# A change to a kernel

A Trainium2 kernel in Tile. Each change is traced through the code before it is run; then its result is given, and at the end why.

## The inputs

From the reference program:

~~~python
D_MODEL = 2048
BATCH = 1
SEQ = 256
DEPTH = 2
GRID_W = 64
N_BRANCH = 4
BRANCH_W = D_MODEL // N_BRANCH
SHORT_CONV = 3
HEAD_DIM = 64
N_Q_HEADS = BRANCH_W // HEAD_DIM
N_KV_HEADS = 2
KV_W = N_KV_HEADS * HEAD_DIM
Q_BLOCK = 128
ROPE_THETA = 10000.0
RWKV_N = 64
RWKV_H = BRANCH_W // RWKV_N
DECAY_LORA = 96
ICLR_LORA = 96
LONG_CONV = 31
RMS_EPS = 1e-6
GN_EPS = 64e-5
LN_EPS = 1e-5
SPLIT_SIZES = (
    BRANCH_W, BRANCH_W, BRANCH_W, BRANCH_W,
    BRANCH_W, KV_W, KV_W, BRANCH_W,
    BRANCH_W, BRANCH_W, BRANCH_W, BRANCH_W,
    BRANCH_W, BRANCH_W, BRANCH_W,
    N_BRANCH * D_MODEL,
)
P_IN = 13 * BRANCH_W + 2 * KV_W + N_BRANCH * D_MODEL
kernel_name = "bidir_parallel_hybrid_conv_gqa_rwkv7_conformer"
_first_inputs = setup_inputs
_narrow_inputs = setup_inputs
~~~

The reference program's inputs, by name, type and shape:

~~~text
x: float32 [1, 256, 2048]
norm_g: float32 [2, 2048]
w_in: float32 [2, 2048, 15104]
b_gate: float32 [2, 4, 2048]
conv_a_w: float32 [2, 3, 512]
q_norm_g: float32 [2, 64]
k_norm_g: float32 [2, 64]
w0: float32 [2, 2, 512]
w_lora_a: float32 [2, 2, 2048, 96]
w_lora_b: float32 [2, 2, 96, 512]
a0: float32 [2, 2, 512]
a_lora_a: float32 [2, 2, 2048, 96]
a_lora_b: float32 [2, 2, 96, 512]
mu_rkv: float32 [2, 2, 3, 512]
k_k: float32 [2, 512]
k_a: float32 [2, 512]
r_k: float32 [2, 8, 64]
gn_g: float32 [2, 512]
gn_b: float32 [2, 512]
dw_w: float32 [2, 31, 512]
dw_b: float32 [2, 512]
ln_g: float32 [2, 512]
ln_b: float32 [2, 512]
w_branch: float32 [2, 4, 512, 2048]
w_out: float32 [2, 2048, 2048]
final_norm_g: float32 [2048]
~~~

## The kernel

This version passes the check below. Parts that the changes do not touch are left out, as marked.

~~~python
import math
from contextlib import ExitStack, contextmanager
import numpy as np
import concourse.bass as bass
import concourse.tile as tile
from concourse import mybir
from concourse._compat import with_exitstack
F32 = mybir.dt.float32
F32R = mybir.dt.float32r
AF = mybir.ActivationFunctionType
ALU = mybir.AluOpType
AX = mybir.AxisListType
PSUM = bass.MemoryType.PSUM
DRAM = bass.MemoryType.DRAM
P = 128
D = 2048
S = 256
DEPTH = 2
W = 512
KT = D // P
NT = W // P
CH = 64
NCH = S // CH
LORA = 96
DECAY = math.exp(-0.5)
PAR = {}
# ... lines 27 to 32 left out
NPAR = _n
CST = {}
# ... lines 35 to 40 left out
NCST = _n
NKEEP = CST["bdones"]
C_A, C_B, C_C, C_D = 0, 2048, 2048 + 1280, 2048 + 1280 + 2048
C_G = 13 * W + 256
# ... lines 45 to 52 left out
    def hp(base, i):
        return [base + i * 64 + j for j in range(64)] + [base + (i + 4) * 64 + j for j in range(64)]
# ... lines 55 to 68 left out
TILES = tile_order()
SP, DVE, ACT = mybir.EngineType.SP, mybir.EngineType.DVE, mybir.EngineType.Activation
BR_ORDER = (0, 1, 3, 2)
def stream_order():
    t = lambda *names: [("B",) + x[:2] for n in names for x in TILES if x[0] in n]
    m = lambda br: [("M", br, g) for g in range(8)]
    return ([("L", j, 0) for j in range(3)] + t(("c_k", "c_r", "c_v"), ("k", "v"),
                                                ("q", "b_z", "a_cg", "a_x", "a_bg", "a_z"), ("d_gate", "d_val"))
            + [x for y in zip(m(0), m(1)) for x in y] + t(("d_z",)) + m(3) + t(("c_z",)) + m(2) + [("O", 0, g) for g in range(8)])
STREAM = stream_order()
NCHUNK = sum({"L": 2, "B": 2, "M": 5, "O": 4}[x[0]] for x in STREAM)
class Arena:
    U = 32
    def __init__(self, ap, words):
        self.ap, self.n = ap, words // self.U
        self.when = np.zeros(self.n)
        self.used = np.zeros(self.n, bool)
        self.live = {}
        self.peak = 0
    def get(self, words, keep=False, take=True, now=0.0):
        m = -(-words // self.U)
        best = None
        i = 0
        while i < self.n:
            if self.used[i]:
                i += 1
                continue
            e = i
            while e < self.n and not self.used[e]:
                e += 1
            if e - i >= m:
# ... lines 100 to 104 left out
        if best is None:
            if not take:
                return False
            raise MemoryError(f"arena: {words} words asked, {(~self.used).sum() * self.U} free, live "
                              + str(sorted(v[1] * self.U for v in self.live.values())))
        j = best[1]
        if not take:
            return True
        self.used[j:j + m] = True
        self.peak = max(self.peak, int(self.used.sum()) * self.U * 4)
        return j, m
    def free(self):
        return int((~self.used).sum()) * self.U
    def put(self, j, m, when):
        self.used[j:j + m] = False
        self.when[j:j + m] = when
class Side:
    def __init__(self, gen, at, lead):
        self.gen, self.at, self.lead, self.alive = gen, at, lead, True
        self.due = self.want = self.net = 0
        self.purse = self
class Engine:
    def __init__(self, k, name):
        self.k, self.name, self.real = k, name, getattr(k.tc.nc, name)
    def __getattr__(self, op):
        f = getattr(self.real, op)
        def call(out, *args, **kw):
# ... lines 132 to 147 left out
            else:
# ... lines 149 to 151 left out
                if self.name in k.clk:
                    start = max(k.clk[self.name], k.now)
                    k.clk[self.name] = start + cost
                    if k.rushing:
                        start = k.next[self.name] = max(k.next[self.name], k.now + k.BUSY)
                        k.next[self.name] += cost
# ... lines 158 to 163 left out
    def __init__(self, k):
        for n in ("tensor", "vector", "scalar", "gpsimd", "sync"):
            setattr(self, n, Engine(k, n))
class Kern:
    AHEAD = 3
    FAR = 1
    INFL = 1.05
    RAW = 9
    BUSY = 1.2
    SLACK = 0.4
    OVER = 1.5
    MM = -1.0
    RUN = 1056
    MC = -0.7
    PM = -1.5
    HP = -2.5
    LN = -3.6
    LEAD = 1.7
    TWAIT = 24.0
    XSTEP = 1.0
    PARTS = 1
    LATE = 3.0
    LEAD_A = 2.0
    LEAD_B = 1.8
    LEAD_D = 1.4
    TAP = 1.0
    DMA = 2.5
    SLABS = 9
    ARENA = (32 + 474 + 32 + 8 - 8 + 16 - 64 + 128 + 16 + 6 - 88 - 16 - 8 - 16 - 32 * FAR - 32 * PARTS - 16) * 32
    def __init__(self, ctx, tc, io):
        self.tc, self.io = tc, io
        self.now = self.due = self.landed = 0.0
        self.clk = {"vector": 0.0, "scalar": 0.0}
        self.ring = [0.0] * 4
        self.rushing = False
        self.next = dict(self.clk)
        self.nc = Clocked(self)
        pool = lambda name, space=None: ctx.enter_context(
            tc.tile_pool(name=name, bufs=1, space=space) if space else tc.tile_pool(name=name, bufs=1))
        self.cst = pool("cst")
        self.wp = pool("wp")
        self.sp = pool("sp")
        self.ps = pool("ps", PSUM)
        self.dr = pool("dr", DRAM)
        self.n = 0
        self.side = []
        self.cur = None
        self.arena = Arena(self.cst.tile([P, self.ARENA], F32, name="arena"), self.ARENA)
    def a(self, shape, keep=False):
        words = int(np.prod(shape[1:]))
        if self.cur is None:
            t = self.now
            while not self.arena.get(words, keep, False) and self.now < t + 50:
                self.now += 0.2
                self.pump()
        j, m = self.arena.get(words, keep, now=self.now)
        purse = self.cur.purse if self.cur else None
        if purse:
            purse.net += m * Arena.U
        ap = self.arena.ap[:, j * Arena.U:j * Arena.U + words]
        if len(shape) > 2:
            names = "abcd"[:len(shape) - 1]
            ap = ap.rearrange(f"p ({' '.join(names)}) -> p {' '.join(names)}",
                              **{k: v for k, v in zip(names, shape[1:])})
        self.arena.live[id(ap)] = (ap, m, purse, j)
        return ap
    def room(self, words):
        e = self.cur
        e.want, e.net = 0, 0
        while (self.arena.free() < words + 640 + sum(max(0, x.want - x.net) for x in self.side)
               or not self.arena.get(min(words, self.RUN), take=False)):
            yield 0.4
        e.want = words
    def f(self, *aps):
        for ap in aps:
            _, m, purse, j = self.arena.live.pop(id(ap))
            self.arena.put(j, m, max(self.now, self.due, self.landed + 3.0, *self.clk.values()) + self.OVER)
            if purse:
                purse.net -= m * Arena.U
    def slab(self, shape, dt=F32):
        self.n += 1
        return self.sp.tile(shape, dt, tag="slab", bufs=self.SLABS, name=f"slab_{self.n}")
    def scratch(self, shape):
        self.n += 1
        return self.dr.tile(shape, F32, name=f"scratch_{self.n}")
    def a1(self):
        return self.a([P, S])
    def psum(self, tag, bufs):
        self.n += 1
        return self.ps.tile([P, 512], F32, tag=tag, bufs=bufs, name=f"{tag}_{self.n}")
    def pside(self):
        self.ring = self.ring[1:] + [self.now + 1.5]
        return self.psum("sd", 4)
    def add(self, gen, lead=None):
        e = Side(gen, self.now, lead or self.LEAD)
        if self.cur:
            e.purse = self.cur.purse
        self.side.append(e)
        return e
    @contextmanager
    def rush(self):
        self.rushing = True
        with self.tc.high_priority():
            yield
        self.rushing = False
    def step(self, e):
        self.due = max(self.now, e.due)
        self.landed = 0.0
        self.cur = e
        c = next(e.gen, None)
        self.cur = None
        e.due = max(self.due, self.landed)
        if c is None:
            e.alive = False
            self.side.remove(e)
        else:
            e.at = self.now + c if c > 0 else e.due - c if c < 0 else e.due + self.SLACK
    def pump(self):
        for e in list(self.side):
            if e.at <= self.now and max(self.clk.values()) - self.now < e.lead and self.ring[-3] <= self.now:
                self.step(e)
    def drain(self, e):
        t = self.now
        e.lead = max(e.lead, self.LATE)
        while e.alive:
            if self.now > t + 300:
                raise RuntimeError(f"{e.gen.__name__} is stuck: {self.arena.free()} words free, "
                                   f"{[(x.gen.__name__, x.want, x.net, x.at) for x in self.side]}")
            self.now += 0.2
            self.pump()
    def consts(self):
        nc = self.nc
        self.c = self.cst.tile([P, NKEEP], F32, name="consts")
        k = lambda n, w: self.c[:, CST[n]:CST[n] + w]
        self.ident, self.ones = k("ident", P), k("ones", P)
        self.cos, self.sin = k("cos", S), k("sin", S)
        self.mlow, self.mup, self.scan, self.i64 = k("mlow", CH), k("mup", CH), k("scan", S), k("i64", CH)
        self.cen = k("cen", P)
        self.par = []
        for l in range(DEPTH):
            t = self.cst.tile([P, NPAR], F32, name=f"par{l}")
            self.par.append(t)
        e = self.cst.tile([P, 4], F32, name="eps")
        for i, v in enumerate((1e-6, 64e-5, 1e-5)):
            nc.gpsimd.memset(e[:, i:i + 1], v)
        self.e_rms, self.e_gn, self.e_ln = (e[:, i:i + 1] for i in range(3))
        def zeros(name, shape):
            t = self.cst.tile(shape, F32, name=name)
            nc.gpsimd.memset(t, 0.0)
            return t
        self.bd = {n: [zeros(f"bd{n}{i}", [P, *shape]) for i in range(m)] for n, m, shape in
                   (("T", 1, (NT * NCH, P)), ("X", 1, (NT * NCH, 32)), ("K", 1, (NCH, P)), ("E", 2, (4, 2, P)), ("M", 2, (2, P)), ("R", 2, (2, P)))}
        self.kz = zeros("kz", [P, 2, S])
        self.bdS = [zeros(f"bdS{i}", [P, P]) for i in range(4)]
        self.nS = 0
        self.rd = self.cst.tile([P, NT, NCH, CH], F32, name="rd")
    def pc(self, name, i=0):
        o = PAR[name] + i
        return self.par[self.l][:, o:o + 1]
    def stream(self):
        for l in range(DEPTH):
            for j in range(NCHUNK):
                yield self.io["w"][l, j]
    def wtile(self, tag, bufs, dt=F32):
        self.n += 1
        return self.wp.tile([P, 1024], dt, tag=tag, bufs=bufs, name=f"{tag}_{self.n}")
    def load(self):
        src = next(self.src, None)
        if src is None:
            return False
        raw = self.wtile("raw", 3 + self.FAR)
        with self.tc.high_priority():
            self.nc.sync.dma_start(raw, src)
        self.raws.append(raw)
        return True
    def fetch(self):
        nc = self.nc
        while len(self.raws) < 1 + self.FAR and self.load():
            pass
        if not self.raws:
            return False
        raw = self.raws.pop(0)
        hi = self.wtile("hi", 3, F32R)
        with self.tc.high_priority():
            nc.scalar.activation(hi, raw, AF.Copy)
        self.ready.append([hi, None, raw])
# ... lines 350 to 352 left out
    def low(self, w):
        if w[1] is None:
            w[1] = self.wtile("lo", 2, F32R)
            with self.tc.high_priority():
                self.nc.vector.tensor_tensor(w[1], w[2], w[0].bitcast(F32), ALU.subtract)
    def chunk(self):
        while len(self.ready) < self.AHEAD and self.fetch():
            pass
        w = self.ready.pop(0)
        self.low(w)
        if self.ready:
            self.low(self.ready[0])
        return w[:2]
    def passes(self, o, w, xs, first, last):
        nc = self.nc
        hi, lo = w
        for i, (c, x) in enumerate(xs):
            nc.tensor.matmul(o, hi[:, c * P:(c + 1) * P], x[:, 0, :], start=first and i == 0, stop=False)
            nc.tensor.matmul(o, hi[:, c * P:(c + 1) * P], x[:, 1, :], start=False, stop=False)
            self.pump()
        for i, (c, x) in enumerate(xs):
            nc.tensor.matmul(o, lo[:, c * P:(c + 1) * P], x[:, 0, :], start=False, stop=last and i == len(xs) - 1)
            self.pump()
    def wide(self, o, w, xs, first, last):
        nc = self.nc
        hi, lo = w
        for i, (c, x) in enumerate(xs):
            nc.tensor.matmul(o, hi[:, c * P:(c + 1) * P], x, start=first and i == 0, stop=False)
            self.pump()
        for i, (c, x) in enumerate(xs):
            nc.tensor.matmul(o[:, 0], lo[:, c * P:(c + 1) * P], x[:, 0, :], start=False, stop=last and i == len(xs) - 1)
            self.pump()
    def tile_b(self, src):
        self.tiles += 1
        o = self.psum(*(("mb", 1) if self.tiles == 4 else ("mg", 3))).rearrange("p (a t) -> p a t", a=2)
        for j in range(2):
            w = self.chunk()
            self.wide(o, w, [(k % 8, src[k // 4][:, k % 4]) for k in range(j * 8, j * 8 + 8)], j == 0, j == 1)
        return o
    def tile_branch(self, y):
        ps = self.psum("mb", 1)
        w = self.chunk()
        for j in range(2):
            self.passes(ps[:, j * S:(j + 1) * S], w, [(j * NT + k, y[:, k]) for k in range(NT)], True, True)
        return ps.rearrange("p (j t) -> p j t", j=2)
    def whole(self, out, ps):
        nc = self.nc
        with self.tc.high_priority():
            nc.scalar.activation(out, ps[:, 1], AF.Copy)
            nc.vector.tensor_tensor(out, ps[:, 0], out, ALU.add)
        return out
    def operand(self):
        return self.slab([P, 4, 2, S], F32R)
    def split(self, hi, lo, src, scale=1.0):
        nc = self.nc
        nc.scalar.activation(hi, src, AF.Copy, scale=scale)
        nc.vector.scalar_tensor_tensor(lo, src, scale, hi.bitcast(F32), ALU.mult, ALU.subtract)
    def new_rstd(self, sums):
        self.rbc = self.a([P, S], True)
        self.rsqrt(sums, 1.0 / D, self.e_rms, self.rbc)
    def first_x(self):
        nc = self.nc
        self.l = 0
        self.rstd = None
        self.xT = [self.operand() for _ in range(4)]
        self.xs = [self.a([P, 4, S], True) for _ in range(4)]
        with self.tc.high_priority(), self.tc.manual_schedule(engines={SP, ACT, DVE}):
            nc.scalar.preload_act_table_set("natural_log")
            self.load()
            nc.sync.dma_start(self.par[0], self.io["par"][0])
            for g in range(4):
                nc.sync.dma_start(self.xs[g], self.io["xT"][:, 4 * g:4 * g + 4, :])
                if g == 1:
                    self.load()
            self.load()
            nc.sync.dma_start(self.c, self.io["cst"][:, :NKEEP])
            self.load()
            nc.sync.dma_start(self.par[1], self.io["par"][1])
            self.fetch()
            sq = None
            for g, xt in enumerate(self.xs):
                for j in range(4):
                    self.split(self.xT[g][:, j, 0, :], self.xT[g][:, j, 1, :], xt[:, j], self.pc("norm_g", 4 * g + j))
                if g == 1:
                    self.fetch()
            for g, xt in enumerate(self.xs):
                s = self.a([P, 4, S])
                nc.scalar.activation(s, xt, AF.Square)
                if g == 0:
                    sq = s
                    self.fetch()
                else:
                    nc.vector.tensor_tensor(sq, sq, s, ALU.add)
                    self.f(s)
            nc.vector.tensor_tensor(sq[:, 0:2], sq[:, 0:2], sq[:, 2:4], ALU.add)
            nc.vector.tensor_tensor(sq[:, 0], sq[:, 0], sq[:, 1], ALU.add)
            sums = self.pside()[:, :S]
            nc.tensor.matmul(sums, self.ones, sq[:, 0], start=True, stop=True)
            self.new_rstd(sums)
            self.f(sq)
    def late_rstd(self, sq):
        yield 5.0
        sums = self.pside()[:, :S]
        self.nc.tensor.matmul(sums, self.ones, sq[:, 0], start=True, stop=True)
        self.new_rstd(sums)
        self.f(sq)
    def normalise(self, h):
        nc = self.nc
        while self.rstd and self.rstd.alive:
            yield 0.3
        for x in self.xs:
# ... lines 464 to 476 left out
    def evac(self, out, ps):
        self.whole(out, ps)
        if self.raw and self.rstd:
            self.drain(self.rstd)
        if self.raw:
            self.nc.vector.tensor_tensor(out, out, self.rbc, ALU.mult)
    def silu2(self, z):
        nc = self.nc
        s, y = self.a([P, S], True), self.a1()
        self.whole(y, z)
        nc.scalar.activation(s, y, AF.Tanh, scale=0.5)
        nc.vector.scalar_tensor_tensor(s, s, 1.0, y, ALU.add, ALU.mult)
        self.f(y)
        return s
    def finish(self, ys, i, y):
        self.split(ys[:, i, 0, :], ys[:, i, 1, :], y)
    def rsqrt(self, ps, scale, eps, out, made=None):
        nc = self.nc
        def after(i, prev, kind):
            self.tc.add_manual_dep(i.ins, prev.ins.name, mybir.DependencyInfo(kind, mybir.DependencyReason.DATA),
                                   reason="tables")
            return i
        sync, order = mybir.DependencyClass.Sync, mybir.DependencyClass.NoSync
        with self.tc.high_priority():
            if made:
                i = after(nc.scalar.preload_act_table_set("natural_log"), made, sync)
            ln = nc.scalar.activation(out, ps, AF.Ln, scale=scale, bias=eps)
            if made:
                after(ln, i, order)
            i = after(nc.scalar.preload_act_table_set("exp_and_others"), ln, order)
            after(nc.scalar.activation(out, out, AF.Exp, scale=-0.5), i, order)
    def branch_a(self, ys, i, u, bg, z):
        nc = self.nc
        yield from self.room(256)
        y = self.a1()
        w = [self.pc("conv_a", j * NT + i) for j in range(3)]
        nc.vector.tensor_scalar(y, u[:, 0:S], w[0], None, ALU.mult)
        nc.vector.scalar_tensor_tensor(y, u[:, 1:S + 1], w[1], y, ALU.mult, ALU.add)
        nc.vector.scalar_tensor_tensor(y, u[:, 2:S + 2], w[2], y, ALU.mult, ALU.add)
        self.f(u)
        yield 0.9
        nc.vector.tensor_tensor(y, y, bg, ALU.mult)
        nc.vector.tensor_tensor(y, y, z, ALU.mult)
        self.finish(ys, i, y)
        self.f(bg, z, y)
        yield 1.1
    def parts(self, x):
        self.n += 1
        n = int(np.prod(x.shape[1:]))
        t = self.wp.tile([P, 2, 512], F32R, tag="part", bufs=self.PARTS, name=f"part_{self.n}")
        hi, lo = t[:, 0, :n], t[:, 1, :n]
        view = lambda a: a.rearrange("p (a t) -> p a t", a=x.shape[1]) if len(x.shape) > 2 else a
        self.nc.scalar.activation(view(hi), x, AF.Copy)
        self.nc.vector.tensor_tensor(view(lo), x, view(hi).bitcast(F32), ALU.subtract)
        return hi, lo
    def exact(self, ps, stationary, parts):
        hi, lo = parts
        self.nc.tensor.matmul(ps, stationary, hi, start=True, stop=False)
        return self.nc.tensor.matmul(ps, stationary, lo, start=False, stop=True)
    def head_rstd(self, x):
        nc = self.nc
        out = self.a1()
        nc.scalar.activation(out, x, AF.Square)
        parts = self.parts(out)
        yield self.HP
        ps = self.pside()[:, :S]
        self.rsqrt(ps, 1.0 / 64, self.e_rms, out, self.exact(ps, self.bdr, parts))
        yield 0
        return out
    def norm_rope(self, x, rs, g, dst):
        nc = self.nc
        xn = self.a1()
        nc.vector.scalar_tensor_tensor(xn, x, g, rs, ALU.mult, ALU.mult)
        t = self.a1()
        nc.vector.tensor_tensor(t, xn, self.cos, ALU.mult)
        parts = self.parts(xn)
        yield self.HP
        ps = self.pside()
        self.exact(ps[:, :S], self.permr, parts)
        nc.vector.tensor_tensor(xn, ps[:, :S], self.sin, ALU.mult)
        for sl, d in dst:
            nc.vector.tensor_tensor(d, t[sl], xn[sl], ALU.add)
        self.f(t, xn)
        yield self.MM
    def branch_b(self, k, v, qz):
        nc = self.nc
        lo, hi = slice(0, 64), slice(64, 128)
        rs = yield from self.head_rstd(k)
        kz = self.kz
        yield from self.norm_rope(k, rs, self.pc("kg"), [(lo, kz[lo, 0, :]), (hi, kz[hi, 1, :])])
        vt = self.a1()
        ps = self.pside()
# ... lines 569 to 573 left out
        for i in range(NT):
            while len(qz) <= i:
                yield 0.5
            q, bz = qz[i]
            if i == 0:
                ys = self.ys[1] = self.operand()
            yield from self.room(2400)
            rs = yield from self.head_rstd(q)
            qr = self.a1()
            yield from self.norm_rope(q, rs, self.pc("qg"), [(slice(0, P), qr)])
            self.f(q, rs)
            pt = self.a([P, 2, 2, S])
# ... lines 586 to 622 left out
            nc.vector.tensor_tensor(bz, ps[:, :S], bz, ALU.mult)
            self.finish(ys, i, bz)
            self.f(bz)
            yield 0.5
        self.f(vt)
    def conv_d(self, acc, i, u):
        nc = self.nc
        w = lambda j: self.pc("dw_w", j * NT + i)
        a = acc[:, i]
        nc.vector.tensor_scalar(a, u[:, 0:S], w(0), self.dwb2[:, i:i + 1], ALU.mult, ALU.add)
        for j in range(1, 31):
            nc.vector.scalar_tensor_tensor(a, u[:, j:j + S], w(j), a, ALU.mult, ALU.add)
            yield self.TAP
        self.f(u)
    def branch_d(self, acc, convs, dz):
        nc = self.nc
        for i in range(NT):
            while len(convs) <= i:
                yield 0.5
            yield from convs[i]
        while self.merged < 1:
            yield 0.5
        ys = self.ys[3] = self.operand()
        yield 0
        sq = self.a([P, 2, S])
        nc.vector.tensor_tensor(sq[:, 0:2], acc[:, 0:2], acc[:, 2:4], ALU.add)
        nc.vector.tensor_tensor(sq[:, 0], sq[:, 0], sq[:, 1], ALU.add)
        yield self.LN
        ps = self.pside()
        nc.tensor.matmul(ps[:, :S], self.ones, sq[:, 0], start=True, stop=True)
        for i in range(NT):
            nc.vector.scalar_tensor_tensor(acc[:, i], ps[:, :S], -1.0 / W, acc[:, i], ALU.mult, ALU.add)
            nc.scalar.activation(sq[:, int(i > 0)], acc[:, i], AF.Square)
            if i:
                nc.vector.tensor_tensor(sq[:, 0], sq[:, 0], sq[:, 1], ALU.add)
        yield self.LN
        ps = self.pside()
        made = nc.tensor.matmul(ps[:, :S], self.ones, sq[:, 0], start=True, stop=True)
        self.f(sq)
        rs = self.a1()
        self.rsqrt(ps[:, :S], 0.25 / W, self.e_ln, rs, made)
        yield 0
        for i in range(NT):
            while len(dz) <= i:
                yield 0.5
            x = self.a1()
            nc.vector.scalar_tensor_tensor(x, acc[:, i], 0.5, rs, ALU.mult, ALU.mult)
            nc.scalar.activation(x, x, AF.Identity, scale=self.pc("ln_g", i), bias=self.pc("ln_b", i))
            t = self.a1()
            nc.scalar.activation(t, x, AF.Tanh, scale=0.5)
            yield 0
            nc.vector.scalar_tensor_tensor(x, t, 1.0, x, ALU.add, ALU.mult)
            self.f(t)
            nc.vector.scalar_tensor_tensor(x, x, 0.5, dz[i], ALU.mult, ALU.mult)
            self.finish(ys, i, x)
            self.f(x, dz[i])
            yield 1.0
        self.f(rs, acc)
    def rwkv(self, rkv, tl, cz):
        nc = self.nc
        lo, hi = slice(0, 64), slice(64, 128)
        v4 = lambda x: x.rearrange("p (c t) -> p c t", c=NCH)
        ysum = self.a([P, NT, S], True)
        l = self.l
        for d in range(2):
            kb = self.slab([P, NT, NCH, 2, CH])
            rd = self.rd
            dend = self.a([P, NT, NCH], True)
            gs = self.slab([P, NT, NCH, P])
            av2 = self.slab([P, 2, NT, S])
            al, vv = av2[:, 0], av2[:, 1]
            scr = self.scratch([P, NT * NCH, CH])
            flip = lambda x: x[:, ::-1] if d else x
            for p0 in range(0, NT, 2):
                pp = slice(p0, p0 + 2)
                v5 = lambda x: x.rearrange("p a (c t) -> p a c t", c=NCH)
                while self.cv < p0 + 1:
                    yield 0.5
                yield from self.room(3136)
                lbs = []
                for i in range(2):
                    lb = self.a([P, 2, P])
                    nc.gpsimd.dma_start(lb[:LORA], self.io["lorab"][l, d, :, :, (p0 + i) * P:(p0 + i + 1) * P])
                    lbs.append(lb)
                yield 0.3
                r2, k2 = self.a([P, 2, S]), self.a([P, 2, S])
                v2 = vv[:, pp]
                for i in range(2):
                    df = self.a([P, 3, S])
                    for j in range(3):
                        u = rkv[j][:, p0 + i]
                        prv = u[:, S + 1:1:-1] if d else u[:, 0:S]
                        nc.scalar.activation(df[:, j], prv, AF.Copy, scale=self.pc("mu", (d * 3 + j) * NT + p0 + i))
                    yield 0
                    for j, m in enumerate((r2, k2, v2)):
                        u = rkv[j][:, p0 + i]
                        cur = u[:, S:0:-1] if d else u[:, 1:S + 1]
                        o = (d * 3 + j) * NT + p0 + i
                        nc.vector.scalar_tensor_tensor(m[:, i], cur, self.omu[:, o:o + 1], df[:, j], ALU.mult, ALU.add)
                    self.f(df)
                    yield 0.4
                sg, ai = self.a([P, 2, S]), self.a([P, 2, S])
                rs = self.a([P, 2, S])
                for i in range(2):
                    nc.scalar.activation(rs[:, i], k2[:, i], AF.Square, scale=self.pc("k_k", p0 + i))
                yield 0
                for i in range(2):
                    p, lb = p0 + i, lbs[i]
                    ps = self.pside()
                    for j in range(2):
                        nc.tensor.matmul(ps[:, j * S:(j + 1) * S], lb[:LORA, j], tl[j][d][:LORA], start=True, stop=True)
                    self.f(lb)
                    nc.scalar.activation(flip(sg[:, i]), ps[:, :S], AF.Tanh, scale=0.5, bias=self.w0h[:, d * NT + p:d * NT + p + 1])
                    nc.scalar.activation(flip(ai[:, i]), ps[:, S:], AF.Tanh, scale=0.5, bias=self.a0h[:, d * NT + p:d * NT + p + 1])
                    yield 0.8
                parts = self.parts(rs)
                yield self.PM
                ps = self.pside()
                self.exact(ps, self.bdr, parts)
                made = nc.vector.tensor_scalar(rs, ps.rearrange("p (a t) -> p a t", a=2), 1e-24, None, ALU.max)
                self.rsqrt(rs, 1.0, 0.0, rs, made)
                yield 0.8
                nc.vector.tensor_scalar(sg, sg, 0.5, 0.5, ALU.mult, ALU.add)
                for i in range(2):
                    nc.vector.tensor_tensor_scan(sg[:, i], self.scan, sg[:, i], 0.0, ALU.mult, ALU.add)
                pi = self.a([P, 2, NCH, CH + 1])
                nc.vector.memset(pi[:, :, :, 0:1], 1.0)
                nc.scalar.activation(pi[:, :, :, 1:], v5(sg), AF.Exp, scale=-DECAY)
                pv = sg
                nc.scalar.activation(pv, sg, AF.Exp, scale=DECAY)
                yield 1.0
                for i in range(2):
                    nc.vector.scalar_tensor_tensor(rs[:, i], k2[:, i], self.pc("k_k", p0 + i), rs[:, i], ALU.mult, ALU.mult)
                yield 0.6
                nc.vector.scalar_tensor_tensor(v5(al[:, pp]), v5(rs), -1.0, pi[:, :, :, :CH], ALU.mult, ALU.mult)
                nc.vector.scalar_tensor_tensor(rs, ai, 1.0, rs, ALU.add, ALU.mult)
                yield 1.0
                nc.vector.scalar_tensor_tensor(kb[:, pp, :, 1], v5(rs), 0.5, v5(pv), ALU.mult, ALU.mult)
# ... lines 761 to 763 left out
                yield 1.0
                nc.vector.scalar_tensor_tensor(ai, ai, 1.0, k2, ALU.add, ALU.mult)
                self.f(k2)
                nc.vector.tensor_tensor(kb[:, pp, :, 0], v5(ai), v5(pv), ALU.mult)
                self.f(pv)
                yield 1.0
                nc.vector.tensor_tensor(rd[:, pp], v5(r2), pi[:, :, :, 1:], ALU.mult)
                for i in range(2):
                    nc.vector.scalar_tensor_tensor(r2[:, i], r2[:, i], self.pc("r_k", p0 + i), ai[:, i], ALU.mult, ALU.mult)
                self.f(ai)
                yield 1.0
                nc.scalar.activation(dend[:, pp], pi[:, :, :, CH], AF.Copy)
                self.f(pi)
                yield 0
                parts = self.parts(r2)
                yield self.PM
                ps = self.pside()
                self.exact(ps, self.bdr, parts)
                ps2 = ps.rearrange("p (a t) -> p a t", a=2)
                if d == 0:
                    nc.vector.tensor_tensor(ysum[:, pp], ps2, v2, ALU.mult)
                else:
                    nc.vector.tensor_tensor(r2, ps2, v2, ALU.mult)
                    nc.vector.tensor_tensor(ysum[:, pp], ysum[:, pp], r2[:, :, ::-1], ALU.add)
                self.f(r2)
                for p in (p0, p0 + 1):
                    bd = self.bd["K"][0]
# ... lines 791 to 794 left out
                    ps4 = v4(ps)
                    for c in range(NCH):
                        nc.tensor.matmul(ps4[:, c], bd[:, c], kb[:, p, c],
                                         start=True, stop=True)
                    nc.vector.tensor_tensor(gs[:, p, :, 0:CH], ps4[:, :, 0:CH],
                                            self.mlow[:, None, :].to_broadcast([P, NCH, CH]), ALU.mult)
                    nc.scalar.activation(gs[:, p, :, CH:], ps4[:, :, CH:], AF.Copy)
                    nc.gpsimd.dma_start(scr[:, p * NCH:(p + 1) * NCH], gs[:, p, :, CH:])
                    yield 0.8
            self.f(tl[0][d], tl[1][d])
            if d == 1:
                self.f(*rkv)
            self.cur.want = 0
            yield 4.0
            yield from self.room(2304)
            mb = self.a([P, 32, 32])
            for h in range(2):
                for b in range(2):
                    q0, r0 = (h * 2 + b) * 16, h * 64 + b * 32
                    nc.gpsimd.dma_start(mb[q0:q0 + 16], scr[r0:r0 + 32, :, b * 32:b * 32 + 32].rearrange("r n c -> n r c"))
            xi = self.a([P, 32, 32])
            nc.gpsimd.memset(xi[:64], 0.0)
            nc.gpsimd.memset(xi[:64].rearrange("p a b -> p (a b)")[:, ::33], 1.0)
            yield 6.0
            for j in range(31):
                n, m = 31 - j, j + 1
# ... lines 821 to 832 left out
            self.f(xi, xt)
            self.cur.want = 0
            yield from self.room(1500)
            bd = self.bd
            ready = []
# ... lines 838 to 840 left out
            for p in range(NT):
# ... lines 842 to 844 left out
                s0 = None
                while len(ready) <= p:
                    yield 0.3
                bdt = bd["T"][0][:, p * NCH:(p + 1) * NCH]
                for half in range(2):
                    while pre.alive:
                        yield 0.3
                    ex, mk, w = out.pop()
# ... lines 853 to 857 left out
                    def mm2(lhs, rhs, c0=0):
                        ps = self.pside()
                        for c in range(c0, 2):
                            a, b = cols[c]
                            self.blocks(ps[:, a:b], lhs(c), rhs[:, a:b], True, True)
                        return ps
                    j3 = self.a([P, w])
                    with self.rush():
                        nc.scalar.activation(j3, mm2(lambda c: bdt[:, 2 * half + c], qq[:, 0])[:, :w], AF.Copy)
                    yield 0
                    hs = self.a([P, 2, P])
                    c0 = int(first)
                    ps = mm2(lambda c: ex[:, 3, c], j3, c0)[:, :2 * P].rearrange("p (c n) -> p c n", c=2)
                    with self.rush():
                        nc.vector.tensor_tensor(hs[:, c0:, 0:CH], ps[:, c0:, 0:CH], rd[:, p, 2 * half + c0:2 * half + 2], ALU.add)
                        nc.vector.tensor_tensor(hs[:, c0, CH:], ps[:, c0, CH:], self.i64, ALU.add)
                    ls = self.a([P, w])
                    with self.rush():
                        nc.vector.tensor_tensor(ls, mm2(lambda c: mk[:, c], j3)[:, :w], qq[:, 1, :w], ALU.add)
                    self.f(j3)
                    yield 0
                    for c in range(2):
                        a, b = cols[c]
                        ps = self.pside()
                        self.blocks(ps[:, :b - a], ex[:, 2, c], ls[:, a:b], True, s0 is None)
                        if s0 is not None:
                            self.blocks(ps[:, :b - a], s0, hs[:, c, :b - a], False, True)
                            self.f(s0)
                        t0 = P * half + CH * c
                        if b - a == P:
                            bs = self.bdS[self.nS % 4]
                            self.nS += 1
                            with self.rush():
                                nc.scalar.activation(bs[lo, 0:CH], ps[lo, CH:P], AF.Copy)
                                nc.scalar.activation(bs[hi, CH:P], ps[hi, CH:P], AF.Copy)
                        nc.scalar.activation(y[:, t0:t0 + CH], ps[:, 0:CH], AF.Copy)
                        yield 0
                        if b - a == P:
                            ps = self.pside()
                            nc.tensor.transpose(ps[:, :P], bs, self.ident)
                            s0 = self.a([P, P])
                            with self.rush():
                                nc.scalar.activation(s0, ps[:, :P], AF.Copy, scale=dend[:, p, 2 * half + c:2 * half + c + 1])
                            yield 0
                    self.f(hs, ls)
                if p % 2 == 0:
                    continue
                sq = self.a([P, 2, S])
                nc.scalar.activation(sq, y2, AF.Square)
                parts = self.parts(sq)
                yield self.PM
                ps = self.pside()
                made = self.exact(ps, self.bdr, parts)
                self.rsqrt(ps.rearrange("p (a t) -> p a t", a=2), 1.0 / 64, self.e_gn, sq, made)
                yield 0
                nc.vector.tensor_tensor(y2, y2, sq, ALU.mult)
                self.f(sq)
                yield 0.6
                for i in range(2):
                    nc.vector.scalar_tensor_tensor(ysum[:, p - 1 + i], flip(y2[:, i]), self.pc("gn_g", p - 1 + i),
                                                   ysum[:, p - 1 + i], ALU.mult, ALU.add)
                self.f(y2)
                yield 0.4
            self.f(dend)
            self.cur.want = 0
        while self.merged < 2:
            yield 0.5
        ys = self.operand()
        for i in range(NT):
            while len(cz) <= i:
                yield 0.5
            nc.vector.scalar_tensor_tensor(cz[i], ysum[:, i], self.gnb2[:, i:i + 1], cz[i], ALU.add, ALU.mult)
            self.finish(ys, i, cz[i])
            self.f(cz[i])
            yield 0.4
        self.f(ysum)
        self.ys[2] = ys
    def blocks(self, o, w, x, start, stop):
        self.nc.tensor.matmul(o, w, x, start=start, stop=stop)
    def inverses(self, bd, gs, scr, ready):
# ... lines 938 to 947 left out
        t = bd["T"][0]
        n = NT * NCH
        w1 = self.a([P, n, 32])
        ps = self.pside().rearrange("p (c n) -> p c n", c=n)
        for c in range(n):
            for h in range(2):
                hs = slice(h * 64, h * 64 + 64)
                nc.tensor.matmul(ps[h * 64:h * 64 + 32, c], gs[hs, c // NCH, c % NCH, CH:CH + 32], xt[hs, c], start=True, stop=True)
        for h in range(2):
            nc.scalar.activation(w1[h * 64:h * 64 + 32], ps[h * 64:h * 64 + 32], AF.Copy)
# ... lines 958 to 969 left out
    def chunks(self, n, out, bd, al, vv, kb, gs, rd):
# ... lines 971 to 994 left out
        for c in range(2):
            nc.tensor.transpose(ps4[:, c], kc(c), self.ident)
        nc.tensor.matmul(ps4[:, 2], vv[:, p, ts], self.cen, start=True, stop=True)
        nc.tensor.transpose(ps4[:, 3], al[:, p, ts], self.ident)
        for h, (dst, cols) in enumerate(((lo, slice(0, CH)), (hi, slice(CH, P)))):
            for j, src in enumerate((hi, lo)):
                nc.scalar.activation(ex[dst, j, :, CH:], ps4[src, 0:2, cols], AF.Copy)
            for c, src in enumerate((lo, hi)):
                nc.scalar.activation(ex[dst, 2:4, c, cols], ps4[src, 2:4, cols], AF.Copy)
            if h == 0:
                yield 0.6
        out.append((ex, mk, w))
        yield self.PM
    def layer(self, l):
        nc, io = self.nc, self.io
        self.l = l
        par = lambda n, w: self.par[l][:, PAR[n]:PAR[n] + w]
        self.n += 1
        dv = self.cst.tile([P, 24 + 8 + 8 + 4 + 4 + 4], F32, name=f"derived{l}")
        self.omu, self.w0h, self.a0h, self.kah, self.dwb2, self.gnb2 = (
            dv[:, a:b] for a, b in ((0, 24), (24, 32), (32, 40), (40, 44), (44, 48), (48, 52)))
        bg = self.cst.tile([P, 4 * KT], F32, name=f"b_gate{l}")
        nc.vector.tensor_scalar(bg, par("b_gate", 4 * KT), 0.5, None, ALU.mult)
        self.bgh, self.fng = bg, par("fng", KT)
        nc.vector.tensor_scalar(self.omu, par("mu", 24), -1.0, 1.0, ALU.mult, ALU.add)
        for o, n, w, f in ((self.w0h, "w0", 8, 0.5), (self.a0h, "a0", 8, 0.5), (self.kah, "k_a", 4, 0.5),
                           (self.dwb2, "dw_b", 4, 2.0), (self.gnb2, "gn_b", 4, 2.0)):
            nc.vector.tensor_scalar(o, par(n, w), f, None, ALU.mult)
        lt = [self.a([P, S], True) for _ in range(4)]
        tl = [[lt[0], lt[1]], [lt[3], lt[2]]]
        rkv = [self.a([P, NT, S + 2], True) for _ in range(3)]
        for u in rkv:
            nc.vector.memset(u[:, :, 0:1], 0.0)
            nc.vector.memset(u[:, :, S + 1:S + 2], 0.0)
        if l == 0:
            t = self.a([P, 2, P])
            nc.sync.dma_start(t, io["cst"][:, NKEEP:].rearrange("p (a n) -> p a n", a=2))
            rounded = self.cst.tile([P, 2, P], F32R, name="rounded")
            nc.scalar.activation(rounded, t, AF.Copy)
            self.f(t)
            self.bdr, self.permr = rounded[:, 0], rounded[:, 1]
        self.ys = [None] * 4
        self.merged = 0
        got = {}
        gens = [[] for _ in range(4)]
        acc = [None] * 8
        mT = []
        self.raw, self.hk = True, 0
        h = [self.operand() for _ in range(4)]
        norm = self.add(self.normalise(h))
        for n, (kind, a, i) in enumerate(STREAM):
            if n == self.RAW:
                self.drain(norm)
                self.f(self.rbc)
                self.raw, self.xT = False, h
            if kind == "L":
                ps = self.tile_b(self.xT)
                self.evac(lt[a], ps)
                nc.gpsimd.dma_start(lt[3][a * (P - LORA):(a + 1) * (P - LORA)], lt[a][LORA:])
                if a < 2:
                    nc.scalar.activation(lt[a][:LORA], lt[a][:LORA], AF.Tanh)
            elif kind == "B":
                self.tile_in(a, i, self.tile_b(self.xT), got, gens, rkv, tl)
            elif kind == "M":
                self.merge(l, a, i, acc, mT, gens[a])
                self.merged += i == 7
        self.project(l, mT)
    def tile_in(self, name, i, ps, got, gens, rkv, tl):
# ... lines 1063 to 1086 left out
        elif name == "a_z":
            if i == 0:
                self.ys[0] = self.operand()
            gens[0].append(self.add(self.branch_a(self.ys[0], i, got.pop("a_u"), got.pop("a_bg"), self.silu2(ps)), self.LEAD_A))
        elif name == "d_gate":
            got[name] = self.a([P, S], True)
# ... lines 1093 to 1110 left out
    def merge(self, l, br, g, acc, mT, gens):
# ... lines 1112 to 1118 left out
        for e in gens:
            self.drain(e)
        psb = self.tile_branch(self.ys[br])
        if first:
            acc[g] = self.a([P, 2, S], True)
        with self.tc.high_priority():
            nc.vector.scalar_tensor_tensor(acc[g] if first else z, z, 1.0, psb, ALU.add, ALU.mult)
        if not first:
            nc.vector.tensor_tensor(acc[g], acc[g], z, ALU.add)
        self.f(z)
        if last:
            if g % 2 == 0:
                mT.append(self.operand())
            m, j = mT[-1], g % 2 * 2
            with self.tc.high_priority():
                self.split(m[:, j:j + 2, 0, :], m[:, j:j + 2, 1, :], acc[g], 0.25)
            self.f(acc[g])
    def project(self, l, mT):
# ... lines 1137 to 1139 left out
        if not last:
            self.x1 = self.dr.tile([P, KT, S], F32, name=f"x{l}")
            self.l = l + 1
        xT, xs, sq = [], [], None
        for g in range(8):
# ... lines 1145 to 1148 left out
            if g < 7:
# ... lines 1150 to 1156 left out
                else:
                    nc.vector.tensor_tensor(sq, sq, s, ALU.add)
                    self.f(s)
            elif not last:
                for j in range(2):
                    ps = self.tile_b(mT)
# ... lines 1163 to 1170 left out
            else:
# ... lines 1172 to 1174 left out
                for j in range(2):
# ... lines 1176 to 1179 left out
                    if j == 0:
                        nc.tensor.matmul(sums, self.ones, sq[:, 0], start=True, stop=False)
                for j in range(2):
                    nc.tensor.matmul(sums, self.ones, s[:, j], start=False, stop=j == 1)
                self.f(s)
            xs.append(xr)
# ... lines 1186 to 1190 left out
            if g % 2 == 0:
                xT.append(self.operand())
            for j in range(2):
                k = 2 * g + j
                self.split(xT[-1][:, k % 4, 0, :], xT[-1][:, k % 4, 1, :], xr[:, j], self.pc("norm_g", k))
        self.xT, self.xs = xT, xs
        if not last:
            return
        self.new_rstd(sums)
        self.f(sq)
        for g in range(8):
            e = nc.gpsimd if g in (3, 6) else nc.vector
            e.tensor_tensor(xs[g], xs[g], self.rbc[:, None, :].to_broadcast([P, 2, S]), ALU.mult)
            (nc.sync if g % 2 else nc.scalar).dma_start(io["out"][:, 2 * g:2 * g + 2], xs[g])
    def run(self):
        self.src = self.stream()
        self.ready, self.raws = [], []
        self.tiles = 0
        self.consts()
        self.first_x()
        with self.tc.manual_schedule(engines={mybir.EngineType.PE}):
            for l in range(DEPTH):
                self.layer(l)
@with_exitstack
def build(ctx: ExitStack, tc: tile.TileContext, io):
    Kern(ctx, tc, io).run()
def constants():
    c = np.zeros((P, NCST), np.float32)
    def put(name, a):
        c[:, CST[name]:CST[name] + a.shape[1]] = a
    i = np.arange(P)
    put("ident", np.eye(P))
    put("bdones", (i[:, None] // 64 == i[None, :] // 64) * 1.0)
# ... lines 1224 to 1247 left out
def pack(inp):
# ... lines 1249 to 1251 left out
    def put(l, name, a):
        a = a.reshape(-1, P)
        par[l, :, PAR[name]:PAR[name] + a.shape[0]] = a.T
# ... lines 1255 to 1269 left out
    def tiles(mat):
        n = mat.shape[1] // P
        return mat.reshape(2, 8, P, n, P).transpose(3, 0, 2, 1, 4).reshape(2 * n, P, 1024)
    for l in range(DEPTH):
        n = 0
        wl, al = f["w_lora_a"][l], f["a_lora_a"][l]
        R = P - LORA
# ... lines 1277 to 1306 left out
def kernel(**inputs):
    import concourse.bacc as _bacc
    import concourse.tile as _tile
    from concourse.bass_utils import run_bass_kernel_spmd as _run
    nc = _bacc.Bacc("TRN2", target_bir_lowering=False, num_devices=1)
    arrays = pack(inputs)
    io = {k: nc.dram_tensor(k, v.shape, mybir.dt.from_np(v.dtype), kind="ExternalInput").ap() for k, v in arrays.items()}
    io["out"] = nc.dram_tensor("out_0_dram", (P, KT, S), F32, kind="ExternalOutput").ap()
    with _tile.TileContext(nc, schedule_with_timeline_sim=True) as tc:
        build(tc, io)
    r = _run(nc, [arrays], core_ids=[0])
# ... lines 1318 to 1320 left out
~~~

## The check

Each version is built for the chip and then run in the instruction-level simulator with its race detector on. The run must end, and the outputs must be finite and agree with the reference within bounds. A version can fail by a data race, a semaphore race, a deadlock, NaN or inf, wrong values, a read of memory that it has not written, or a refusal by the build. The simulator fills memory that was never written with NaN and refuses most reads of bytes that still belong to an earlier tile. Tile gives a tile its slot at its first write; tiles of one tag take their slots in the order in which the code first writes them, while other ready work may be reordered; a deadlock over slots is found when the kernel is built.

## Change 1, to the kernel above

~~~diff
--- before.py
+++ after.py
@@ -538,7 +538,7 @@
         out = self.a1()
         nc.scalar.activation(out, x, AF.Square)
         parts = self.parts(out)
-        yield self.HP
+        yield 2 * self.HP
         ps = self.pside()[:, :S]
         self.rsqrt(ps, 1.0 / 64, self.e_rms, out, self.exact(ps, self.bdr, parts))
         yield 0
@@ -640,14 +640,13 @@
             while len(convs) <= i:
                 yield 0.5
             yield from convs[i]
-        while self.merged < 1:
+        while not self.lull:
             yield 0.5
-        ys = self.ys[3] = self.operand()
-        yield 0
+        yield from self.room(800)
         sq = self.a([P, 2, S])
         nc.vector.tensor_tensor(sq[:, 0:2], acc[:, 0:2], acc[:, 2:4], ALU.add)
         nc.vector.tensor_tensor(sq[:, 0], sq[:, 0], sq[:, 1], ALU.add)
-        yield self.LN
+        yield 2 * self.LN
         ps = self.pside()
         nc.tensor.matmul(ps[:, :S], self.ones, sq[:, 0], start=True, stop=True)
         for i in range(NT):
@@ -661,6 +660,10 @@
         self.f(sq)
         rs = self.a1()
         self.rsqrt(ps[:, :S], 0.25 / W, self.e_ln, rs, made)
+        while self.merged < 1:
+            yield 0.5
+        ys = self.ys[3] = self.operand()
+        self.cur.want = 0
         yield 0
         for i in range(NT):
             while len(dz) <= i:
@@ -699,9 +702,10 @@
                 while self.cv < p0 + 1:
                     yield 0.5
                 yield from self.room(3136)
+                buf = self.a([P, 2 * NCH * (CH + 1)])
                 lbs = []
                 for i in range(2):
-                    lb = self.a([P, 2, P])
+                    lb = buf[:, i * 2 * P:(i + 1) * 2 * P].rearrange("p (j n) -> p j n", j=2)
                     nc.gpsimd.dma_start(lb[:LORA], self.io["lorab"][l, d, :, :, (p0 + i) * P:(p0 + i + 1) * P])
                     lbs.append(lb)
                 yield 0.3
@@ -731,7 +735,6 @@
                     ps = self.pside()
                     for j in range(2):
                         nc.tensor.matmul(ps[:, j * S:(j + 1) * S], lb[:LORA, j], tl[j][d][:LORA], start=True, stop=True)
-                    self.f(lb)
                     nc.scalar.activation(flip(sg[:, i]), ps[:, :S], AF.Tanh, scale=0.5, bias=self.w0h[:, d * NT + p:d * NT + p + 1])
                     nc.scalar.activation(flip(ai[:, i]), ps[:, S:], AF.Tanh, scale=0.5, bias=self.a0h[:, d * NT + p:d * NT + p + 1])
                     yield 0.8
@@ -745,7 +748,7 @@
                 nc.vector.tensor_scalar(sg, sg, 0.5, 0.5, ALU.mult, ALU.add)
                 for i in range(2):
                     nc.vector.tensor_tensor_scan(sg[:, i], self.scan, sg[:, i], 0.0, ALU.mult, ALU.add)
-                pi = self.a([P, 2, NCH, CH + 1])
+                pi = buf.rearrange("p (a c t) -> p a c t", a=2, c=NCH)
                 nc.vector.memset(pi[:, :, :, 0:1], 1.0)
                 nc.scalar.activation(pi[:, :, :, 1:], v5(sg), AF.Exp, scale=-DECAY)
                 pv = sg
@@ -773,7 +776,7 @@
                 self.f(ai)
                 yield 1.0
                 nc.scalar.activation(dend[:, pp], pi[:, :, :, CH], AF.Copy)
-                self.f(pi)
+                self.f(buf)
                 yield 0
                 parts = self.parts(r2)
                 yield self.PM
@@ -805,6 +808,7 @@
             if d == 1:
                 self.f(*rkv)
             self.cur.want = 0
+            self.lull = d == 1
             yield 4.0
             yield from self.room(2304)
             mb = self.a([P, 32, 32])
@@ -1004,7 +1008,7 @@
             if h == 0:
                 yield 0.6
         out.append((ex, mk, w))
-        yield self.PM
+        yield self.HP
     def layer(self, l):
         nc, io = self.nc, self.io
         self.l = l
@@ -1035,6 +1039,7 @@
             self.bdr, self.permr = rounded[:, 0], rounded[:, 1]
         self.ys = [None] * 4
         self.merged = 0
+        self.lull = False
         got = {}
         gens = [[] for _ in range(4)]
         acc = [None] * 8
@@ -1208,7 +1213,7 @@
         self.tiles = 0
         self.consts()
         self.first_x()
-        with self.tc.manual_schedule(engines={mybir.EngineType.PE}):
+        with self.tc.manual_schedule(engines={mybir.EngineType.PE, ACT, DVE}):
             for l in range(DEPTH):
                 self.layer(l)
 @with_exitstack
~~~

### Trace

1. The hunks in order.
- `head_rstd`: `yield 2 * self.HP` (−5.0); model time only, while the one `part` slot is held.
- `branch_d` head: the gate becomes `self.lull`, `room(800)` is added, the `slab` allocation of `ys[3]` leaves, and the first `LN` yield doubles.
- `branch_d` tail: `ys[3] = self.operand()` now follows `rsqrt` and `merged >= 1`, then `want = 0`.
- `rwkv`: new arena region `buf` of 2·4·65 = 520 words; `lb` are views of it.
- `self.f(lb)` removed.
- `pi` becomes a view of `buf`.
- `self.f(pi)` becomes `self.f(buf)`.
- `self.lull = d == 1`.
- `chunks`: last yield −1.5 becomes −2.5.
- `layer`: `self.lull = False`.
- `run`: `manual_schedule` covers ACT and DVE besides PE; touches the tags `part` (1), `sd` (4), `mg` (3), `mb` (1), `hi` (3), `lo` (2), `raw` (4), `slab` (9).

2. Do the views fit `buf`? `lb` for i=0 is words 0..255, for i=1 words 256..511, each viewed [P, 2, 128], the shape the old `self.a([P, 2, P])` had. `pi` is 2·4·65 = 520 words, the whole region. The arena rounds to 17 units, 544 words. All indices stay inside.

3. Who writes the bytes before each read? The GpSimd DMA writes `lb[:LORA]`, partitions 0..95, and the matmul reads `lb[:LORA, j]`, the same partitions, as the SBUF stationary operand. For `pi`: the memset writes column 0 of each of the 8 groups (words 0, 65, …, 455) on 128 partitions, and the Exp writes columns 1..64. Reads `pi[..., :CH]`, `pi[..., 1:]` and `pi[..., CH]` all fall on written words, including 512..519 and partitions 96..127, which the DMA never touched.

4. Can `pi` overwrite `lb` before the matmuls read it? The four matmuls (i=0,1; j=0,1) are traced before the memset and the Exp. All are accesses to the single `arena` tile, and Tile draws write-after-read edges from a tile's access history. The Exp also depends by data: matmul → Tanh into `sg` → scan → Exp. The memset stands on DVE behind `tensor_scalar(sg, sg, 0.5, 0.5, ...)`, which reads both Tanh results, and each Tanh read the PSUM of both of its matmuls. The overlap is ordered twice.

5. Does the arena's bookkeeping hold? `f` pops `self.arena.live[id(ap)]`. `buf` is the object `self.a` returned, so `self.f(buf)` finds it; `lb` and `pi` are views and neither is freed any longer. One get and one put per `p0` trip, for (d, p0) = (0,0), (0,2), (1,0), (1,2). The put comes after `activation(dend[:, pp], pi[:, :, :, CH], ...)`, the last read.

6. Arena peak in the `p0` trip. Old, at the first `df`: lb 512 + r2, k2 1024 + df 768 = 2304. New: 544 + 1024 + 768 = 2336. At `rs`: old 512 + 1024 + 1536 = 3072, new 3104. At `pi`: old 1024 + 1536 + 544 = 3104, new 3104. The maximum stays under `room(3136)`. Fragmentation shifts, with one early 544-word run instead of a late one; `room` demands a run of `min(words, RUN)` = 1056 first, so `buf` itself is always placed.

7. When is `lull` set, and can `branch_d` starve? `layer` resets it before any generator of the layer exists. `rwkv` sets it after the `p0` loop of d=1, right after freeing `rkv` (3·1056 words) and `tl`. Reaching d=1 needs the whole d=0 pass; its printed outside gates are `self.cv`, fed by the c_k, c_r, c_v tiles early in `STREAM`, and its `room` calls, which wait for free arena words. `merged < 2` comes after. `drain(gens[3])` at the first merge of branch 3 pumps all sides for up to 300 model units, so `rwkv` advances until `lull` turns true. `lull` then stays true to the layer's end. No cycle in Python order appears.

8. `room(800)` in `branch_d`. Need: `sq` 512, freed before `rs` 256; then `want = 0`. Afterwards `x`, `t` take 512 unreserved; the old code reserved nothing in this branch at all, so the change adds protection. While waiting, `room` zeroes `e.want`, so two waiters do not block each other; `branch_d` is blocked only while `rwkv` holds `want` 2304 or 1500, which it resets with `self.cur.want = 0`. `self.f(rs, acc)` cannot keep others waiting, since the generator ends at that step and leaves `self.side`. The `dz` frees go to the purse recorded at allocation.

9. Is `ys[3]` ready for its reader? `merge` drains `gens` before `tile_branch(self.ys[br])`. The allocation still follows `merged >= 1`; `merged` becomes 1 after merge (0, 7), before d_z and m(3). The slab is first written in `finish`, after `dz[0]` exists, as before. It can now come later than before, after the d=1 slabs `kb`, `gs`, `av2`. Live then: h ×4, `ys[1]` until merge (1, 7), three of `rwkv`, `ys[3]`: 9 at most, with `ys[0]` fully read by then. The budget `SLABS = 9` holds.

10. ACT and DVE pinned to trace order: can a slot wait on a later instruction? A cycle needs a tile whose first write is traced while all slots hold tiles with readers traced later.
- `hi`: `chunk` fetches until `ready` has 3; the previous chunk's matmuls are already traced. Three live.
- `lo`: current and next, two live.
- `raw`: raw n is read by `low`; at a fetch the unread ones are at most ready's two without `lo` plus two in `raws`; the tail of `fetch` is left out.
- `sd`: in the printed generators every `pside()` is read before the next yield; the middle of `branch_b`, `chunks`, `inverses` is left out.
- `part`: `parts()` writes on ACT and DVE, then yields before `exact`. This tile is held across a yield.

11. The `part` case in detail. If generator A holds `part` and B calls `parts()`, B's ACT write needs A's matmuls done. PE was already pinned, and tag order fixed. A cycle would need A's `exact` to sit on PE behind a matmul needing ACT work traced after B's write, such as a `hi` copy. Callers: `branch_b` and `rwkv` only; `branch_d` uses `self.ones` directly. The longer hold in `head_rstd` widens the window. `branch_b` runs on k, v, q tiles while `rwkv` is in d=0, whose `parts` calls sit in two `p0` trips. Nothing printed excludes overlap, and the model times depend on `call`, which is left out. The suspicion stays possible, not shown.

12. Table order in `rsqrt`: the manual deps run preload → Ln → preload → Exp in trace order, so pinning ACT agrees with them. Nested `high_priority` changes nothing in data edges. The yield changes in `chunks` and `LN` move trace positions only; every edge is still drawn by Tile.

13. Weighing. No certain fault follows from the printed lines. Values are unchanged, as the arithmetic is untouched. Possible faults, ranked: a build-time deadlock on the single `part` slot under pinned ACT and DVE (step 11); an arena `MemoryError` from the shifted interleaving (steps 6, 8). The riskiest new access is the memset into `pi` over `lb`, closed by `nc.vector.tensor_scalar(sg, sg, 0.5, 0.5, ...)` ahead of it and Tile's edge on `arena`. The forecast is a pass, with real deadlock risk.

Verdict before the run: it passes the check (chance of passing: 60 in 100).

### Result

The version deadlocked.

~~~text
DeadlockException: Deadlock detected!
Tile raw_191_1419 (needed by I-1420, InstDMACopy from kernel.py::161) is waiting for a slot of tag 'raw' of pool 'wp' (bufs=4); all of that tag's slots are held by raw_169_1286, raw_174_1317, raw_183_1361, raw_187_1389.
Tile part_182_1353 (needed by I-1354, InstActivation from kernel.py::161) is waiting for a slot of tag 'part' of pool 'wp' (bufs=1); all of that tag's slots are held by part_181_1345.
If the tiles on a line above must be live at the same time, raise bufs= for their tag or give some of them another tag.
  line 1320, in kernel: with _tile.TileContext(nc, schedule_with_timeline_sim=True) as tc:
~~~

## Trying a fix

Step 11 found it. part_182 waits for part_181 in the one slot; consecutive numbers leave no `pside()` between them, so part_181's `exact` is traced after I-1354. ACT, pinned by the `run` line, stops there; the raw wait is likely its consequence. Parts ownership must last until `exact`.

~~~diff
--- before.py
+++ after.py
@@ -208,4 +208,5 @@
         self.n = 0
         self.side = []
+        self.held = False
         self.cur = None
         self.arena = Arena(self.cst.tile([P, self.ARENA], F32, name="arena"), self.ARENA)
@@ -530,5 +531,11 @@
         self.nc.vector.tensor_tensor(view(lo), x, view(hi).bitcast(F32), ALU.subtract)
         return hi, lo
+    def claim(self, x):
+        while self.held:
+            yield 0.2
+        self.held = True
+        return self.parts(x)
     def exact(self, ps, stationary, parts):
+        self.held = False
         hi, lo = parts
         self.nc.tensor.matmul(ps, stationary, hi, start=True, stop=False)
@@ -538,5 +545,5 @@
         out = self.a1()
         nc.scalar.activation(out, x, AF.Square)
-        parts = self.parts(out)
+        parts = yield from self.claim(out)
         yield 2 * self.HP
         ps = self.pside()[:, :S]
@@ -550,5 +557,5 @@
         t = self.a1()
         nc.vector.tensor_tensor(t, xn, self.cos, ALU.mult)
-        parts = self.parts(xn)
+        parts = yield from self.claim(xn)
         yield self.HP
         ps = self.pside()
@@ -739,5 +746,5 @@
                     nc.scalar.activation(flip(ai[:, i]), ps[:, S:], AF.Tanh, scale=0.5, bias=self.a0h[:, d * NT + p:d * NT + p + 1])
                     yield 0.8
-                parts = self.parts(rs)
+                parts = yield from self.claim(rs)
                 yield self.PM
                 ps = self.pside()
@@ -779,5 +786,5 @@
                 self.f(buf)
                 yield 0
-                parts = self.parts(r2)
+                parts = yield from self.claim(r2)
                 yield self.PM
                 ps = self.pside()
@@ -909,5 +916,5 @@
                 sq = self.a([P, 2, S])
                 nc.scalar.activation(sq, y2, AF.Square)
-                parts = self.parts(sq)
+                parts = yield from self.claim(sq)
                 yield self.PM
                 ps = self.pside()
~~~

All five printed `parts` calls now wait until the previous owner has traced `exact`, so a new part write depends only on earlier matmuls. No holder waits for `room` while it owns the slot, so the wait ends. SBUF size is unchanged. The waits shift the interleaving: arena placement, a left-out caller of `parts`, or the `sd` bank that `chunks` keeps across `yield 0.6` could still fail. A pass is more likely than not. Chance of passing: 70 in 100.

The patched version passed the check.

The run confirms that separating the five printed `parts` windows clears the deadlock; the patched version was not run on a chip. The patch cures the fault and keeps every hunk of the change, giving up only the tracing of a second `parts` inside a hold. The runs do not show whose calls overlapped, which matmul held PE in front of the `exact` of `part_181`, or that the `raw` wait was a consequence. The `ps4` that `chunks` reads after `yield 0.6` remains a place to check.

## Why change 1 failed

The rule comes from the message and the code: a write into a one-slot tag waits for the last reader of the tile before it, and on pinned engines that reader must not stand behind work that needs this write or anything queued behind it. Two such cycles fit the printed code. PE may meet a matmul that needs a `hi` or `lo` traced after I-1354. Or the `exact` of `part_182` may be traced before that of `part_181`, which the change's `yield 2 * self.HP` in `head_rstd` makes easier; pinned PE alone then closes the cycle. Tracing the readers before the next tile's first write excludes both. In the earlier kernel only PE was pinned, so ACT and DVE could run the `hi` and `lo` work past a waiting `parts()`. The build stops here.

On a chip. The build stops while the instructions are being ordered, so no program exists and nothing reaches a chip.

The trace in hindsight. Step 11 described the cycle and then let it go: "The suspicion stays possible, not shown." Step 13 still forecast a pass, although the printed code does not keep two `parts()` windows apart: `pump` steps any due generator, and nothing guards `part`. Step 11 also counted only "two `p0` trips", missing `self.parts(sq)` on the odd `p` trips, which d=0 also runs. Its claim that a cycle would need a matmul "needing ACT work traced after B's write" is too narrow: B's own `exact`, which needs B's write itself, is enough if it is traced before A's.

Step 4's claim that "each Tanh read the PSUM of both of its matmuls" is false: the Tanh into `sg` reads `ps[:, :S]`, the j=0 product, and the one into `ai` reads `ps[:, S:]`, the j=1 product; Tile's edge on `arena` still orders the j=1 matmuls before `pi`. Step 8's "blocked only while" is too narrow, since `room` adds up every side's `want`, `branch_b`'s 2400 included, and also needs the free words themselves. Step 10's claim that "every `pside()` is read before the next yield" overlooks the printed end of `chunks`, where `ps4` (its allocation is left out) is read again after `yield 0.6`; the patched version passed with that hold in place. Step 9's count of nine stands on the printed lines, as merge (0, 7) reads `ys[0]` before `merged` reaches 1. Step 6's figures check: 2336 and 3104 against 3136. The second fault named, an arena `MemoryError`, did not arise in either run.

To carry over. When a change pins more engines to trace order, or moves or lengthens the yields between a tile's write and its read, check every tag whose tile is held across a yield. Ask whether another generator can write that tag in the window with all slots held, and whether the reader that would free a slot then stands, on a pinned engine, behind work that needs the new write or something queued behind it. If both can happen the build can deadlock; if nothing printed excludes them, the forecast should weigh that heavily.
